# A change to a kernel

A Trainium2 kernel in Tile for eight cores. Each change is traced through the code before it is run; then its result is given, and at the end why.

## The inputs

From the reference program:

~~~python
D_MODEL = 2048
BATCH = 1
SEQ = 256
DEPTH = 1
CHUNK = 64
D_MIX = D_MODEL
D_A = D_MIX // 2
D_B = D_MIX - D_A
GROUP_DIM = 64
N_GROUPS_A = D_A // GROUP_DIM
N_GROUPS_B = D_B // GROUP_DIM
CONV_A_WIDTH = 3
CONV_B_WIDTH = 31
D_IN = 3 * D_A + 2 * D_B
D_FF = 4 * D_MODEL
EPS = 1e-6
HEAD_DIM = 128
H_A = 4
H_B = 6
H_C = 6
N_HEADS = H_A + H_B + H_C
H_SOFT = H_B + H_C
MIX_WIDTH = N_HEADS * HEAD_DIM
N_BRANCH = 3
D_FF_2 = -(-(8 * D_MODEL) // (3 * 256)) * 256
Q_BLOCK = 128
MOBA_BLOCK = 256
MOBA_TOPK = 3
MOBA_Q_CHUNK = 32
DILATIONS = ((128, 1), (512, 4), (2048, 16))
BAND_BLOCK = 128
N_BUCKETS = 32
MAX_DISTANCE = 2048
RMS_EPS = 1e-6
NEG_INF = -1e30
_drawn_inputs = setup_float32
def setup_float32(seed=0):
    out = dict(first_inputs(seed))
    for name, value in second_inputs(seed + 1).items():
        if name != "x":
            out[name + "_2"] = value
    return out
def setup_float32(seed=0):
    import zlib
    import numpy as np
    out = dict(_drawn_inputs(seed))
    spreads = {}
    factors = {'ln_b_gain': 5.358,
     'ln_b_bias': 6.458,
     'mix_post_gain': 3.519,
     'mlp_pre_gain': 4.043,
     'mlp_post_gain': 4.452,
     'g_mix_2': 8.0,
     'q_gain_2': 8.0,
     'k_gain_2': 8.0,
     'g_ffn_2': 6.31}
    for name, (base, spread) in spreads.items():
        noise = np.random.default_rng([zlib.crc32(name.encode()), seed]).standard_normal(out[name].shape)
        drawn = base * np.exp(spread * noise) if base else spread * noise
        out[name] = __import__('jax').numpy.asarray(drawn.astype(out[name].dtype))
    for name, factor in factors.items():
        out[name] = (out[name] * factor).astype(out[name].dtype)
    return out
def setup_inputs():
    return {k: jnp.asarray(v).astype(jnp.bfloat16) for k, v in setup_float32(0).items()}
~~~

## The kernel

This version passes the check below. Parts that the changes do not touch are left out, as marked.

~~~python
import math
import ml_dtypes
import numpy as np
import concourse.bass as bass
from concourse import mybir
AF = mybir.ActivationFunctionType
OP = mybir.AluOpType
BF = mybir.dt.bfloat16
F32 = mybir.dt.float32
HF = mybir.dt.float16
AX = mybir.AxisListType
ALL8 = [list(range(8))]
EPS = 1e-6
OWN = ("core_a", "core_b", "hbm")
RING = 31
def input_shard_spec():
    return {
        "conv_a_w": (None, None, OWN),
        "conv_b_w": (None, None, OWN),
        "conv_b_bias": (None, OWN),
        "w_out": (None, None, OWN),
        "ln_b_gain": (None, OWN),
# ... lines 23 to 32 left out
def bucket_of(d):
    if d < 16:
        return d
    return min(31, 16 + int(math.log(d / 16.0) / math.log(2048 / 16.0) * 16))
# ... lines 37 to 45 left out
        mult = (1 if d <= 128 else 0) + (1 if d % 4 == 0 else 0) + (1 if d % 16 == 0 else 0)
# ... lines 47 to 52 left out
def kernel(tc, ins, outs):
    nc = tc.nc
    V, S, T, P, SY = nc.vector, nc.scalar, nc.tensor, nc.gpsimd, nc.sync
# ... lines 56 to 64 left out
    def sync_after(inst, dep):
        tc.add_manual_dep(
            inst.ins, dep.ins.name,
            mybir.DependencyInfo(mybir.DependencyClass.Sync, mybir.DependencyReason.DATA),
            reason="paced load",
        )
    from contextlib import ExitStack
    table = {"load": None, "users": []}
    def order_after(inst, dep):
        tc.add_manual_dep(
            inst, dep.name,
            mybir.DependencyInfo(mybir.DependencyClass.NoSync, mybir.DependencyReason.SCHED_ONLY),
            reason="activation table",
        )
    def ACT(**kw):
        a = S.activation(**kw)
        if table["load"] is not None:
            order_after(a.ins, table["load"])
        table["users"].append(a.ins)
        return a
    def act_set(i):
        load = mybir.InstLoadActFuncSet(
            act_func_set_id=i, name=nc.get_next_instruction_name(), engine=mybir.EngineType.Activation,
            ins=[], outs=[])
        S.add_instruction(load)
        for u in table["users"]:
            order_after(load, u)
        table["load"], table["users"] = load, []
    with ExitStack() as es:
        es.enter_context(tc.manual_schedule(engines={
            mybir.EngineType.PE, mybir.EngineType.Activation, mybir.EngineType.SP}))
        cst = es.enter_context(tc.tile_pool(name="cst", bufs=1))
        act = es.enter_context(tc.tile_pool(name="act", bufs=1))
        sm = es.enter_context(tc.tile_pool(name="sm", bufs=2))
        wp = es.enter_context(tc.tile_pool(name="wp", bufs=RING))
        mm = es.enter_context(tc.tile_pool(name="mm", bufs=5, space=bass.MemoryType.PSUM))
        mi = es.enter_context(tc.tile_pool(name="mi", bufs=3, space=bass.MemoryType.PSUM))
        dr = es.enter_context(tc.tile_pool(name="dr", bufs=1, space=bass.MemoryType.DRAM))
        def acc(parts=128, n=256):
            return mm.tile([parts, n], F32, tag="mm", name="mmt")
        def misc(parts=128, n=256, dt=F32):
            return mi.tile([parts, n], dt, tag="mi", name="mit")
        def fs(nm):
            return sm.tile([128, 256], F32, tag="f", name=nm, bufs=10)
        def bs(nm, dt=BF):
            return sm.tile([128, 256], dt, tag="b", name=nm, bufs=8)
        def rsq(o, i, scale=1.0, bias=None, power=-0.5):
            ACT(out=o, in_=i, func=AF.Ln, scale=scale, bias=0.0 if bias is None else bias[:o.shape[0], :])
            return ACT(out=o, in_=o, func=AF.Exp, scale=power)
        def tt(eng, o, a, b, op):
            return eng.tensor_tensor(out=o, in0=a, in1=b, op=op)
        def bc(ap2, n):
            return ap2.unsqueeze(1).to_broadcast([128, n, ap2.shape[-1]])
        def ring(nm, dt=BF):
            return wp.tile([128, 8, 256], dt, tag="w", name=nm)
        def flat(t):
            return t[:].rearrange("p a b -> p (a b)")
        def wload(ap, after=None, w=256, rows=128):
            t = ring("wt")
            d = SY.dma_start(out=t[:rows, :, :w], in_=ap)
            if after is not None:
                sync_after(d, after)
            return t
# ... lines 128 to 130 left out
        identb = cst.tile([128, 128], BF, name="identb")
        S.dma_start(out=identb[:], in_=c_identb[:, :])
        rowsA = sm.tile([64, 128], BF, name="rowsA", bufs=1)
        rowsB = sm.tile([64, 128], BF, name="rowsB", bufs=1)
        v16 = lambda nm, n: ins[nm][0].rearrange("(a p) -> a p", p=128)
        S.dma_start(out=rowsA[0:16, :], in_=v16("mix_pre_gain", 16))
        S.dma_start(out=rowsA[16:47, :], in_=ins["conv_b_w"][0])
        S.dma_start(out=rowsA[47:50, :], in_=ins["conv_a_w"][0])
        identf = cst.tile([128, 128], F32, name="identf")
        P.dma_start(out=identf[:], in_=c_ident[:, :])
        epsc = cst.tile([128, 1], F32, name="epsc")
        V.memset(epsc[:], EPS)
        onesb = cst.tile([128, 128], BF, name="onesb")
        V.memset(onesb[:], 1.0)
        onesf = cst.tile([128, 128], F32, name="onesf")
# ... lines 146 to 163 left out
        rowsC = sm.tile([12, 128], BF, name="rowsC", bufs=1)
        P.dma_start(out=rowsC[:], in_=ins["q_gain_2"][0])
        relb = sm.tile([32, 12], BF, name="relb", bufs=1)
        S.dma_start(out=relb[:], in_=ins["rel_bias_2"][:, :])
        oneh = sm.tile([32, 512], BF, name="oneh", bufs=1)
        S.dma_start(out=oneh[:], in_=c_onehot[:, :])
        addc = sm.tile([12, 512], F32, tag="r5", name="addc", bufs=1)
        S.dma_start(out=addc[:], in_=c_addc[:, :])
        tbs = cst.tile([12, 512], BF, name="tbs")
# ... lines 173 to 175 left out
        wup = [wload(wu_v[n % 2, n // 2]) for n in range(5)]
        wd_v = ins["w_down"][0].rearrange("(r i p) n -> i p r n", i=8, p=128)
        vecT = cst.tile([128, 50], F32, name="vecT")
        vecB = cst.tile([128, 53], F32, name="vecB")
        vecC = cst.tile([128, 12], F32, name="vecC")
        g_pre, cbw, caw = vecT[:, 0:16], vecT[:, 16:47], vecT[:, 47:50]
        cbb, ln_g, ln_b, post1 = vecB[:, 0:1], vecB[:, 1:2], vecB[:, 2:3], vecB[:, 3:5]
        g_mlp, g_mix, post2, gffn, kgain = vecB[:, 5:21], vecB[:, 21:37], vecB[:, 37:39], vecB[:, 39:41], vecB[:, 41:53]
        def vec_transpose(dst, src, n):
            pA = misc(128, n, BF)
            T.transpose(pA[:], src[0:n, :], identb[0:n, 0:n])
            V.tensor_copy(dst[:], pA[:])
        sqj = flat(ring("sqj"))
        xss = sm.tile([128, 2], F32, name="xss")
        xr = sm.tile([128, 2], F32, name="xr")
        xT = act.tile([128, 2, 8, 256], BF, name="xT")
# ... lines 192 to 197 left out
        for a in range(2):
            for q in range(2):
                pt = mi.tile([128, 8, 128], BF, tag="mi", name="ptx")
# ... lines 201 to 211 left out
        Rx = cst.tile([128, 256], F32, tag="R", name="Rx", bufs=2)
        V.tensor_copy(Rx[:], pR[:])
        for k in range(16):
            V.scalar_tensor_tensor(out=uT[k % 2][:, k // 2, :], in0=xT[:, k % 2, k // 2, :], scalar=g_pre[:, k:k + 1],
                                   in1=Rx[:], op0=OP.mult, op1=OP.mult)
        x_own = cst.tile([128, 2, 256], F32, tag="own", name="x_own", bufs=2)
        V.tensor_copy(x_own[:], xT[:, :, bass.ds(pidv, 1), :].rearrange("p i o t -> p i (o t)"))
        dgt = [ring("dgw%d" % i)[:].rearrange("p a (b c) -> p (a b) c", c=128) for i in range(3)]
        dgw = [dgt[j // 16][:, j % 16, :] for j in range(34)]
        for j in range(34):
# ... lines 222 to 229 left out
        gpad = sm.tile([128, 286], HF, name="gpad", bufs=1)
# ... lines 231 to 234 left out
        cvp = sm.tile([128, 258], HF, name="cvp", bufs=1)
# ... lines 236 to 244 left out
        pcb = acc()
# ... lines 246 to 250 left out
        AGP = "R p f -> S p R f"
        AGS = "R p f -> S (R p) f"
        def send(cc, sem, dst, src, **kw):
            inc = cc.remote_dma_broadcast_einops(dst, src, remote_sem=sem, **kw)
            cc.wait_inc(sem, inc, acquire=[dst])
        def stat_row(sqs):
            pr = misc(1, 256)
            for n, s in enumerate(sqs):
                T.matmul(pr[:], lhsT=onesb[:, 0:1], rhs=s, start=n == 0, stop=n == len(sqs) - 1)
            row = sm.tile([1, 256], F32, tag="row", name="row")
            V.tensor_copy(row[:], pr[:])
            return row
        def gain_mul(o, i, g, n):
            if n % 8 in (3, 5, 7):
                V.tensor_scalar(out=o, in0=i, scalar1=g, scalar2=None, op0=OP.mult)
            else:
                ACT(out=o, in_=i, func=AF.Copy, scale=g)
        def sigmoid(x):
            e = fs("sge")
            V.tensor_scalar(out=e[:], in0=x[:], scalar1=-80.0, scalar2=None, op0=OP.max)
            ACT(out=e[:], in_=e[:], func=AF.Exp, scale=-1.0)
            ACT(out=e[:], in_=e[:], func=AF.Ln, bias=1.0)
            ACT(out=e[:], in_=e[:], func=AF.Exp, scale=-1.0)
            return e
        def stat_sum(dst):
            ps = misc()
            T.matmul(ps[:], lhsT=onesf[0:8, :], rhs=dst[:], start=True, stop=True)
            return ps
        def rms_from(ps, nm):
            r = cst.tile([128, 256], F32, tag="R", name=nm, bufs=2)
            rsq(r[:], ps[:], 1.0 / 2048, epsc)
            return r
        yas = bs("yas", HF)
        tt(V, yas[:], pca[:], bR[:], OP.mult)
        gcs = bs("gcs", HF)
        ACT(out=gcs[:], in_=pcb[:], func=AF.Identity, bias=cbb)
        gsq = bs("gsq")
        ACT(out=gsq[:], in_=pcb[:], func=AF.Square, bias=cbb)
        gf = fs("gf")
        ACT(out=gf[:], in_=pcb[:], func=AF.Identity, bias=cbb)
        act_set(6)
        yd = ring("yd", HF)
        ybd = ring("ybd", HF)
        lst = cst.tile([8, 512], F32, name="lst")
        with tc.collective(replica_groups=ALL8, shared_outs=[yd[:], ybd[:], lst[:]], sems=3) as cc:
            prl = misc(1, 512)
            T.matmul(prl[:, 0:256], lhsT=onesb[:, 0:1], rhs=gcs[:], start=True, stop=True)
            T.matmul(prl[:, 256:512], lhsT=onesb[:, 0:1], rhs=gsq[:], start=True, stop=True)
            lrow = sm.tile([1, 512], F32, tag="r5", name="lrow", bufs=1)
            e1a = V.tensor_scalar(out=lrow[:], in0=prl[:], scalar1=1.0 / 1024, scalar2=None, op0=OP.mult)
            send(cc, cc.sems[0], lst[:], lrow[:], repeat=AGS)
            send(cc, cc.sems[1], yd[:], yas[:], repeat=AGP)
            pl = misc(128, 512)
            T.matmul(pl[:], lhsT=onesf[0:8, :], rhs=lst[:], start=True, stop=True)
            lv = fs("lv")
            ACT(out=lv[:], in_=pl[:, 0:256], func=AF.Square)
            lt = fs("lt")
            tt(V, lt[:], gf[:], pl[:, 0:256], OP.subtract)
            tt(V, lv[:], pl[:, 256:512], lv[:], OP.subtract)
            V.tensor_scalar(out=lv[:], in0=lv[:], scalar1=0.0, scalar2=EPS, op0=OP.max, op1=OP.add)
            rsq(lv[:], lv[:])
            tt(V, lt[:], lt[:], lv[:], OP.mult)
            V.tensor_scalar(out=lt[:], in0=lt[:], scalar1=ln_g, scalar2=ln_b, op0=OP.mult, op1=OP.add)
            sl = sigmoid(lt)
            ybs = bs("ybs", HF)
            wup += [wload(wu_v[n % 2, n // 2], after=e1a) for n in range(5, 8)]
            wdn = [wload(wd_v[0], after=e1a)]
            e1b = tt(V, ybs[:], lt[:], sl[:], OP.mult)
            send(cc, cc.sems[2], ybd[:], ybs[:], repeat=AGP)
            wdn += [wload(wd_v[i], after=e1b) for i in (1, 2)]
        def two_piece(wt, rhs, m):
            p = acc()
            for i in range(2):
                for r in range(8):
                    T.matmul(p[:], lhsT=wt[i][:, r, m * 128:(m + 1) * 128], rhs=rhs(i, r),
                             start=(i == 0 and r == 0), stop=(i == 1 and r == 7))
            return p
        od = [ring("od%d" % m, HF) for m in range(2)]
        zd = [ring("zd%d" % i, HF) for i in range(8)]
        ost = cst.tile([8, 256], F32, tag="st", name="ost", bufs=3)
        hst = cst.tile([8, 256], F32, tag="st", name="hst", bufs=3)
        go = sm.tile([128, 2, 256], HF, name="go", bufs=1)
        with tc.collective(replica_groups=ALL8, shared_outs=[od[0][:], od[1][:], ost[:]], sems=3) as cc:
# ... lines 334 to 340 left out
            for m in range(2):
# ... lines 342 to 344 left out
                sqs.append(sq[:])
                e2a = V.tensor_scalar(out=go[:, m, :], in0=p[:], scalar1=post1[:, m:m + 1], scalar2=None, op0=OP.mult)
                if m == 0:
                    send(cc, cc.sems[0], od[0][:], go[:, 0, :], repeat=AGP)
            wdn += [wload(wd_v[i], after=e2a) for i in (3, 4)]
            row = stat_row(sqs)
            send(cc, cc.sems[2], ost[:], row[:], repeat=AGS)
            send(cc, cc.sems[1], od[1][:], go[:, 1, :], repeat=AGP)
            Ro = rms_from(stat_sum(ost), "Ro")
            Ro16 = bs("Ro16", HF)
            V.tensor_copy(Ro16[:], Ro[:])
            hT = act.tile([128, 2, 8, 256], HF, name="hT")
            hg = act.tile([128, 2, 8, 256], HF, tag="hg", name="hg")
            for i in range(2):
                for r in range(0, 8, 2):
                    t = sm.tile([128, 2, 256], HF, tag="ht", name="ht")
# ... lines 361 to 365 left out
            h_own = cst.tile([128, 2, 256], F32, tag="own", name="h_own", bufs=2)
            tt(P, h_own[:], go[:], bc(Ro[:], 2), OP.mult)
            tt(P, h_own[:], h_own[:], x_own[:], OP.add)
            hsq = sm.tile([128, 2, 256], BF, tag="hsq", name="hsq", bufs=1)
            tt(P, hsq[:], h_own[:], h_own[:], OP.mult)
        dtb = dr.tile([12, 32 * 513], BF, name="dtb")
        dtw = SY.dma_start(out=dtb[:, :].rearrange("h (q i) -> h q i", i=513)[:, :, 0:512],
                     in_=tbs[:].unsqueeze(1).to_broadcast([12, 32, 512]))
        sync_after(dtw, e2a)
        bias = [cst.tile([128, 256], BF, name="bias%d" % g) for g in range(4)]
        s0 = bass.ds(255 - pid * 32, 256)
        SY.dma_start(out=bias[0][:], in_=c_stick[:, s0])
# ... lines 378 to 381 left out
        gq16 = cst.tile([128, 16], F32, name="gq16")
        gk16 = cst.tile([128, 16], F32, name="gk16")
        ex16 = cst.tile([128, 16], F32, name="ex16")
# ... lines 385 to 389 left out
        V.tensor_scalar(out=gq16[:, 4:16], in0=vecC[:, 0:12], scalar1=128 ** -0.5, scalar2=None, op0=OP.mult)
        gq = cst.tile([128, 2], F32, name="gq")
        gk = cst.tile([128, 2], F32, name="gk")
        exq = cst.tile([128, 2], F32, name="exq")
# ... lines 394 to 396 left out
        with tc.collective(replica_groups=ALL8, shared_outs=[z[:] for z in zd] + [hst[:]], sems=9) as cc:
            zev = []
            def up_done(p, mt):
                zs = bs("zs", HF)
                rl = fs("rl")
                V.scalar_tensor_tensor(out=rl[:], in0=p[:], scalar=0.0, in1=R2[:], op0=OP.max, op1=OP.mult)
                zev.append(ACT(out=zs[:], in_=rl[:], func=AF.Square))
                if mt in (1, 3, 5):
                    wdn.append(wload(wd_v[5 + mt // 2], after=zev[-1]))
                send(cc, cc.sems[mt], zd[mt][:], zs[:], repeat=AGP)
            for b in range(4):
                ps = [acc() for _ in range(2)]
                if b == 0:
                    order = [(i, r, m) for i in range(2) for r in range(8) for m in range(2)]
                else:
                    order = [(i, r, m) for m in range(2) for i in range(2) for r in range(8)]
                for (i, r, m) in order:
                    T.matmul(ps[m][:], lhsT=wup[2 * b + i][:, r, m * 128:(m + 1) * 128], rhs=hg[:, i, r, :],
                             start=(i == 0 and r == 0), stop=(i == 1 and r == 7))
                    if b == 0 and (i, r, m) == (0, 5, 1):
                        row = stat_row([hsq[:, 0, :], hsq[:, 1, :]])
                        send(cc, cc.sems[8], hst[:], row[:], repeat=AGS)
                    if b == 0 and (i, r, m) == (1, 6, 1):
                        R2 = rms_from(stat_sum(hst), "R2")
                    if i == 1 and r == 7:
                        up_done(ps[m], 2 * b + m)
        w2v = ins["w_in_2"][0].rearrange("(r i p) (s n) -> s i p r n", i=2, p=128, n=2048)
        own = bass.ds(pid * 256, 256)
        wk, wq, wv = [[wload(w2v[s_, i][:, :, own], after=zev[7]) for i in range(2)] for s_ in (1, 0, 2)]
        w2g = ins["w_in_2"][0].rearrange("(r i p) (s n) -> s i p r n", i=2, p=128, n=2048)
        wg = [[wload(w2g[3, i][:, :, own], after=zev[7]) for i in range(2)]]
        fd = [ring("fd%d" % m, HF) for m in range(2)]
        fst = cst.tile([8, 256], F32, tag="st", name="fst", bufs=3)
        hst2 = cst.tile([8, 256], F32, tag="st", name="hst2", bufs=3)
        gz = sm.tile([128, 2, 256], HF, name="gz", bufs=1)
        with tc.collective(replica_groups=ALL8, shared_outs=[fd[0][:], fd[1][:], fst[:]], sems=3) as cc:
            pz = [acc() for _ in range(2)]
            for m, i in [(m, i) for i in range(4) for m in range(2)] + [(m, i) for m in range(2) for i in range(4, 8)]:
                if True:
                    for r in range(8):
                        T.matmul(pz[m][:], lhsT=wdn[i][:, r, m * 128:(m + 1) * 128], rhs=zd[i][:, r, :],
                                 start=(i == 0 and r == 0), stop=(i == 7 and r == 7))
            sqs = []
            for m in range(2):
                sq = bs("sq")
                ACT(out=sq[:], in_=pz[m][:], func=AF.Square)
                sqs.append(sq[:])
                e4a = V.tensor_scalar(out=gz[:, m, :], in0=pz[m][:], scalar1=post2[:, m:m + 1], scalar2=None, op0=OP.mult)
                if m == 0:
                    send(cc, cc.sems[0], fd[0][:], gz[:, 0, :], repeat=AGP)
            row = stat_row(sqs)
            send(cc, cc.sems[2], fst[:], row[:], repeat=AGS)
            send(cc, cc.sems[1], fd[1][:], gz[:, 1, :], repeat=AGP)
            wg += [[wload(w2g[4 + b, i][:, :, own], after=e4a) for i in range(2)] for b in range(2)]
            Rz = rms_from(stat_sum(fst), "Rz")
            Rz16 = bs("Rz16", HF)
            V.tensor_copy(Rz16[:], Rz[:])
            hm = act.tile([128, 2, 8, 256], HF, tag="hg", name="hm")
            for i in range(2):
                for r in range(0, 8, 2):
                    t = sm.tile([128, 2, 256], HF, tag="ht", name="ht")
# ... lines 458 to 462 left out
            h2_own = cst.tile([128, 2, 256], F32, tag="own", name="h2_own", bufs=2)
            tt(P, h2_own[:], gz[:], bc(Rz[:], 2), OP.mult)
            tt(P, h2_own[:], h2_own[:], h_own[:], OP.add)
            hsq2 = sm.tile([128, 2, 256], BF, tag="hsq", name="hsq2", bufs=1)
            tt(P, hsq2[:], h2_own[:], h2_own[:], OP.mult)
        kd = [ring("kd%d" % i, HF) for i in range(2)]
        vd = [ring("vd%d" % i) for i in range(2)]
        qd = cst.tile([128, 8, 2, 32], HF, name="qd")
        ksend = sm.tile([128, 2, 256], HF, name="ksend", bufs=1)
        vsend = sm.tile([128, 2, 256], BF, name="vsend", bufs=1)
        qsend = sm.tile([128, 8, 2, 32], HF, name="qsend", bufs=1)
        with tc.collective(replica_groups=ALL8,
                           shared_outs=[kd[0][:], kd[1][:], vd[0][:], vd[1][:], qd[:], hst2[:]], sems=6) as cc:
            def hmr(i, r):
                return hm[:, i, r, :]
            pk = [acc() for _ in range(4)]
            for i in range(2):
                for r in range(8):
                    for m in range(4):
                        T.matmul(pk[m][:], lhsT=(wk, wq)[m // 2][i][:, r, (m % 2) * 128:(m % 2 + 1) * 128],
                                 rhs=hmr(i, r), start=(i == 0 and r == 0), stop=(i == 1 and r == 7))
                    if (i, r) == (0, 5):
                        row = stat_row([hsq2[:, 0, :], hsq2[:, 1, :]])
                        send(cc, cc.sems[5], hst2[:], row[:], repeat=AGS)
            R3 = rms_from(stat_sum(hst2), "R3")
            pcol = misc(128, 2)
            for a in range(2):
                T.matmul(pcol[:, a:a + 1], lhsT=hst2[:, a * 128:(a + 1) * 128], rhs=onesf[0:8, 0:1],
                         start=True, stop=True)
            r3c = cst.tile([128, 2], F32, name="r3c")
            rsq(r3c[:], pcol[:], 1.0 / 2048, epsc)
            def headnorm(items, view, sends):
                st = []
                for (p, m, gain, dst) in items:
                    a = fs("hn")
                    tt(V, a[:], p[:], R3[:], OP.mult)
                    s = bs("hs")
                    ACT(out=s[:], in_=a[:], func=AF.Square)
                    st.append((a, s))
                rrs = []
                for n, (p, m, gain, dst) in enumerate(items):
                    pss = misc()
                    T.matmul(pss[:], lhsT=onesb[:], rhs=st[n][1][:], start=True, stop=True)
                    rr = fs("hr")
                    ACT(out=rr[:], in_=pss[:], func=AF.Ln, scale=1.0 / 128, bias=epsc[:])
                    rrs.append(rr)
                for n, (p, m, gain, dst) in enumerate(items):
                    rr = rrs[n]
                    ACT(out=rr[:], in_=rr[:], func=AF.Exp, scale=exq[:, m:m + 1])
                    V.scalar_tensor_tensor(out=dst, in0=view(st[n][0][:]), scalar=gain[:, m:m + 1], in1=view(rr[:]),
                                           op0=OP.mult, op1=OP.mult)
                    if sends:
                        sends[n]()
            headnorm([(pk[0], 0, gk, ksend[:, 0, :]), (pk[1], 1, gk, ksend[:, 1, :])], lambda a: a, [
                lambda: send(cc, cc.sems[0], kd[0][:], ksend[:, 0, :], repeat=AGP),
                lambda: send(cc, cc.sems[1], kd[1][:], ksend[:, 1, :], repeat=AGP)])
            headnorm([(pk[2], 0, gq, qsend[:, :, 0, :]), (pk[3], 1, gq, qsend[:, :, 1, :])],
                     lambda a: a.rearrange("p (s q) -> p s q", q=32), [])
            send(cc, cc.sems[4], qd[:], qsend[:], rearrange="R p S h q -> S p R h q")
            for a in range(2):
                pv = acc()
                for i in range(2):
                    for r in range(8):
                        T.matmul(pv[:], lhsT=hm[:, i, r, a * 128:(a + 1) * 128], rhs=wv[i][:, r, :],
                                 start=(i == 0 and r == 0), stop=(i == 1 and r == 7))
                e5 = ACT(out=vsend[:, a, :], in_=pv[:], func=AF.Copy, scale=r3c[:, a:a + 1])
                send(cc, cc.sems[2 + a], vd[a][:], vsend[:, a, :], repeat=AGP)
        wb_v = ins["w_branch_2"][0].rearrange("(i r p) n -> i p r n", p=128, r=8)
        wb = [wload(wb_v[i], after=e5) for i in range(2)]
        wo2_v = ins["w_out_2"][0].rearrange("(r i p) n -> i p r n", i=2, p=128)
        wo2 = [wload(wo2_v[i], after=e5) for i in range(2)]
        gate = [[None, None] for _ in range(3)]
        gin = {}
        def gate_mm(b):
            for m in range(2):
                p = two_piece(wg[b], hmr, m)
                a = fs("ga")
                tt(V, a[:], p[:], R3[:], OP.mult)
                gin[b, m] = a
        def gate_act(b):
            for m in range(2):
                e = sigmoid(gin[b, m])
                g = cst.tile([128, 256], BF, name="gate%d%d" % (b, m))
                V.tensor_copy(g[:], e[:])
                gate[b][m] = g
        aos = [sm.tile([128, 8, 32], BF, name="aos%d" % x, bufs=1) for x in range(2)]
# ... lines 549 to 551 left out
        def att_scores(g):
            ps = misc()
            for j in range(4):
                T.matmul(ps[32 * j:32 * j + 32, :], lhsT=qd[:, 2 * g + j // 2, j % 2, :],
                         rhs=kd[j % 2][:, 2 * g + j // 2, :], start=True, stop=True)
            z = sm.tile([128, 256], F32, tag="az", name="az", bufs=4)
            tt(V, z[:], ps[:], bias[g][:], OP.add)
            zs_[g] = z
        def att_stick():
# ... lines 561 to 570 left out
            tot = sm.tile([128, 1], F32, tag="tot", name="tot")
# ... lines 572 to 577 left out
        def att_soft(g):
            z = zs_[g]
            mx = sm.tile([128, 1], F32, tag="mx", name="mx", bufs=3)
            V.tensor_reduce(out=mx[:], in_=z[:], axis=AX.X, op=OP.max, negate=True)
            e = fs("ae")
            den = sm.tile([128, 1], F32, tag="den", name="den", bufs=3)
            ACT(out=e[:], in_=z[:], func=AF.Exp, bias=mx[:], accum_out=den[:])
            V.reciprocal(den[:], den[:])
            pn = bs("pn")
            V.tensor_scalar(out=pn[:], in0=e[:], scalar1=den[:], scalar2=None, op0=OP.mult)
            pns[g] = pn
        def att_out(g):
            pn = pns[g]
            pt = misc(128, 256, BF)
            for k in range(2):
                T.transpose(pt[:, k * 128:(k + 1) * 128], pn[:, k * 128:(k + 1) * 128], identb[:])
            pT = bs("pT")
            V.tensor_copy(pT[:], pt[:])
            po = misc(128, 128)
            for j in range(4):
                R, h = 2 * g + j // 2, j % 2
                for k in range(2):
                    T.matmul(po[:, 32 * j:32 * j + 32], lhsT=vd[k][:, R, h * 128:(h + 1) * 128],
                             rhs=pT[:, k * 128 + 32 * j:k * 128 + 32 * j + 32], start=k == 0, stop=k == 1)
            return ACT(out=aos[g // 2][:, 4 * (g % 2):4 * (g % 2) + 4, :],
                in_=po[:].rearrange("p (j q) -> p j q", q=32), func=AF.Copy)
        with tc.collective(replica_groups=ALL8, shared_outs=[aod[0][:], aod[1][:]], sems=2) as cc:
# ... lines 605 to 610 left out
            att_soft(3)
            gate_act(0)
            gate_mm(1)
            att_out(1)
            att_out(0)
            send(cc, cc.sems[0], aod[0][:], aos[0][:].rearrange("p j q -> p (j q)"), repeat=AGP)
            att_out(2)
            e6 = att_out(3)
            send(cc, cc.sems[1], aod[1][:], aos[1][:].rearrange("p j q -> p (j q)"), repeat=AGP)
            gate_act(1)
# ... lines 621 to 623 left out
        gu = []
        def gu_load(b, s_, after):
            w = 256 if b < 2 else 192
            cols = bass.ds(pid * 704 + b * 256, w)
            if s_ == 0:
                gu.append([])
            gu[b].append([wload(gu_v[s_, i][:, :, cols], w=w, after=after) for i in range(2)])
# ... lines 631 to 633 left out
        xst = cst.tile([8, 256], F32, tag="st", name="xst", bufs=3)
        heads = [range(0, 4), range(4, 10), range(10, 16)]
        with tc.collective(replica_groups=ALL8, shared_outs=[md[0][:], md[1][:], xd[0][:], xd[1][:], xst[:]],
                           sems=5) as cc:
            for m in range(2):
                terms = []
                for b in range(3):
                    p = acc()
                    hs = heads[b]
                    for hd in hs:
                        rhs = aod[hd // 8][:].rearrange("p r (j q) -> p j r q", q=32)[:, hd % 8]
                        T.matmul(p[:].rearrange("p (r q) -> p r q", q=32), lhsT=wb[hd // 8][:, hd % 8, m * 128:(m + 1) * 128],
                                 rhs=rhs, start=hd == hs[0], stop=hd == hs[-1])
                    t = fs("bt")
                    tt(V, t[:], p[:], gate[b][m][:], OP.mult)
                    terms.append(t)
                tt(V, terms[0][:], terms[0][:], terms[1][:], OP.add)
                ms = bs("ms")
                e7 = tt(V, ms[:], terms[0][:], terms[2][:], OP.add)
                send(cc, cc.sems[m], md[m][:], ms[:], repeat=AGP)
            gu_load(0, 1, e7)
            x2 = cst.tile([128, 2, 256], F32, tag="own", name="x2", bufs=2)
            px = [acc() for _ in range(2)]
# ... lines 657 to 669 left out
                sqs.append(sq[:])
            row = stat_row(sqs)
            send(cc, cc.sems[4], xst[:], row[:], repeat=AGS)
        for b in range(1, 3):
            for s_ in range(2):
                gu_load(b, s_, e8)
        ad = [ring("ad%d" % i) for i in range(6)]
        R4 = None
        x2tok = cst.tile([128, 2, 256], F32, tag="own", name="x2tok", bufs=2)
        with tc.collective(replica_groups=ALL8, shared_outs=[a[:] for a in ad], sems=6) as cc:
            for b in range(3):
# ... lines 681 to 695 left out
                for m in range(2):
# ... lines 697 to 700 left out
                    uR = fs("uR")
                    tt(V, uR[:n, :], ps[1, m][:], R4[:n, :], OP.mult)
                    az = bs("azs")
                    tt(V, az[:n, :], uR[:n, :], gR[:n, :], OP.mult)
                    i = 2 * b + m
                    send(cc, cc.sems[i], ad[i][:n], az[:n, :], repeat=AGP)
                if b == 0:
                    for a in range(2):
                        pxt = misc()
                        for m in range(2):
                            T.transpose(pxt[:, m * 128:(m + 1) * 128], x2[:, m, a * 128:(a + 1) * 128], identf[:])
                        V.tensor_copy(x2tok[:, a, :], pxt[:])
        d2_v = ins["w_down_2"][0].rearrange("(r k) n -> k r n", k=704)
        wd2 = [wload(d2_v[i * 128:(i + 1) * 128]) for i in range(5)] + [wload(d2_v[640:704], rows=64)]
        outd = [ring("outd%d" % a) for a in range(2)]
        with tc.collective(replica_groups=ALL8, shared_outs=[outd[0][:], outd[1][:]], sems=2) as cc:
            for a in range(2):
                p = acc()
                for i in range(6):
                    kk = 128 if i < 5 else 64
                    for r in range(8):
                        T.matmul(p[:], lhsT=ad[i][:kk, r, a * 128:(a + 1) * 128], rhs=wd2[i][:kk, r, :],
                                 start=(i == 0 and r == 0), stop=(i == 5 and r == 7))
                os_ = bs("os")
                tt(V, os_[:], p[:], x2tok[:, a, :], OP.add)
                send(cc, cc.sems[a], outd[a][:], os_[:], repeat=AGP)
                SY.dma_start(out=out[0, a * 128:(a + 1) * 128, :].rearrange("p (r n) -> p r n", r=8), in_=outd[a][:])
~~~

## The check

Each version is built for the chip and then run in the instruction-level simulator with its race detector on. The run must end, and the outputs must be finite and agree with the reference within bounds. A version can fail by a data race, a semaphore race, a deadlock, NaN or inf, wrong values, a read of memory that it has not written, or a refusal by the build. The simulator fills memory that was never written with NaN and refuses most reads of bytes that still belong to an earlier tile. Tile gives a tile its slot at its first write; tiles of one tag take their slots in the order in which the code first writes them, while other ready work may be reordered; a deadlock over slots is found when the kernel is built.

## Change 1, to the kernel above

~~~diff
--- before.py
+++ after.py
@@ -108,9 +108,11 @@
             return sm.tile([128, 256], F32, tag="f", name=nm, bufs=10)
         def bs(nm, dt=BF):
             return sm.tile([128, 256], dt, tag="b", name=nm, bufs=8)
+        rlast = [None]
         def rsq(o, i, scale=1.0, bias=None, power=-0.5):
             ACT(out=o, in_=i, func=AF.Ln, scale=scale, bias=0.0 if bias is None else bias[:o.shape[0], :])
-            return ACT(out=o, in_=o, func=AF.Exp, scale=power)
+            rlast[0] = ACT(out=o, in_=o, func=AF.Exp, scale=power)
+            return rlast[0]
         def tt(eng, o, a, b, op):
             return eng.tensor_tensor(out=o, in0=a, in1=b, op=op)
         def bc(ap2, n):
@@ -181,6 +183,10 @@
         g_pre, cbw, caw = vecT[:, 0:16], vecT[:, 16:47], vecT[:, 47:50]
         cbb, ln_g, ln_b, post1 = vecB[:, 0:1], vecB[:, 1:2], vecB[:, 2:3], vecB[:, 3:5]
         g_mlp, g_mix, post2, gffn, kgain = vecB[:, 5:21], vecB[:, 21:37], vecB[:, 37:39], vecB[:, 39:41], vecB[:, 41:53]
+        def warm(n, rhs):
+            p = misc()
+            for _ in range(n):
+                T.matmul(p[:], lhsT=identb[:], rhs=rhs, start=True, stop=True)
         def vec_transpose(dst, src, n):
             pA = misc(128, n, BF)
             T.transpose(pA[:], src[0:n, :], identb[0:n, 0:n])
@@ -214,6 +220,7 @@
         for k in range(16):
             V.scalar_tensor_tensor(out=uT[k % 2][:, k // 2, :], in0=xT[:, k % 2, k // 2, :], scalar=g_pre[:, k:k + 1],
                                    in1=Rx[:], op0=OP.mult, op1=OP.mult)
+        warm(14, xT[:, 0, 0, :])
         x_own = cst.tile([128, 2, 256], F32, tag="own", name="x_own", bufs=2)
         V.tensor_copy(x_own[:], xT[:, :, bass.ds(pidv, 1), :].rearrange("p i o t -> p i (o t)"))
         dgt = [ring("dgw%d" % i)[:].rearrange("p a (b c) -> p (a b) c", c=128) for i in range(3)]
@@ -286,36 +293,40 @@
         ACT(out=gcs[:], in_=pcb[:], func=AF.Identity, bias=cbb)
         gsq = bs("gsq")
         ACT(out=gsq[:], in_=pcb[:], func=AF.Square, bias=cbb)
-        gf = fs("gf")
-        ACT(out=gf[:], in_=pcb[:], func=AF.Identity, bias=cbb)
-        act_set(6)
         yd = ring("yd", HF)
         ybd = ring("ybd", HF)
         lst = cst.tile([8, 512], F32, name="lst")
         with tc.collective(replica_groups=ALL8, shared_outs=[yd[:], ybd[:], lst[:]], sems=3) as cc:
             prl = misc(1, 512)
             T.matmul(prl[:, 0:256], lhsT=onesb[:, 0:1], rhs=gcs[:], start=True, stop=True)
-            T.matmul(prl[:, 256:512], lhsT=onesb[:, 0:1], rhs=gsq[:], start=True, stop=True)
+            prs = misc(1, 256)
+            T.matmul(prs[:], lhsT=onesb[:, 0:1], rhs=gsq[:], start=True, stop=True)
             lrow = sm.tile([1, 512], F32, tag="r5", name="lrow", bufs=1)
-            e1a = V.tensor_scalar(out=lrow[:], in0=prl[:], scalar1=1.0 / 1024, scalar2=None, op0=OP.mult)
+            ACT(out=lrow[:, 0:256], in_=prl[:, 0:256], func=AF.Copy, scale=1.0 / 1024)
+            e1a = V.tensor_scalar(out=lrow[:, 256:512], in0=prs[:], scalar1=1.0 / 1024, scalar2=None, op0=OP.mult)
+            warm(10, gcs[:])
             send(cc, cc.sems[0], lst[:], lrow[:], repeat=AGS)
             send(cc, cc.sems[1], yd[:], yas[:], repeat=AGP)
-            pl = misc(128, 512)
-            T.matmul(pl[:], lhsT=onesf[0:8, :], rhs=lst[:], start=True, stop=True)
+            gf = fs("gf")
+            ACT(out=gf[:], in_=pcb[:], func=AF.Identity, bias=cbb)
+            act_set(6)
+            pl, pl2 = misc(), misc()
+            T.matmul(pl[:], lhsT=onesf[0:8, :], rhs=lst[:, 0:256], start=True, stop=True)
+            T.matmul(pl2[:], lhsT=onesf[0:8, :], rhs=lst[:, 256:512], start=True, stop=True)
             lv = fs("lv")
-            ACT(out=lv[:], in_=pl[:, 0:256], func=AF.Square)
+            ACT(out=lv[:], in_=pl[:], func=AF.Square)
             lt = fs("lt")
-            tt(V, lt[:], gf[:], pl[:, 0:256], OP.subtract)
-            tt(V, lv[:], pl[:, 256:512], lv[:], OP.subtract)
+            tt(V, lt[:], gf[:], pl[:], OP.subtract)
+            tt(V, lv[:], pl2[:], lv[:], OP.subtract)
             V.tensor_scalar(out=lv[:], in0=lv[:], scalar1=0.0, scalar2=EPS, op0=OP.max, op1=OP.add)
             rsq(lv[:], lv[:])
+            act_set(18)
             tt(V, lt[:], lt[:], lv[:], OP.mult)
-            V.tensor_scalar(out=lt[:], in0=lt[:], scalar1=ln_g, scalar2=ln_b, op0=OP.mult, op1=OP.add)
-            sl = sigmoid(lt)
-            ybs = bs("ybs", HF)
             wup += [wload(wu_v[n % 2, n // 2], after=e1a) for n in range(5, 8)]
             wdn = [wload(wd_v[0], after=e1a)]
-            e1b = tt(V, ybs[:], lt[:], sl[:], OP.mult)
+            ybs = bs("ybs", HF)
+            e1b = ACT(out=ybs[:], in_=lt[:], func=AF.Silu, scale=ln_g, bias=ln_b)
+            act_set(6)
             send(cc, cc.sems[2], ybd[:], ybs[:], repeat=AGP)
             wdn += [wload(wd_v[i], after=e1b) for i in (1, 2)]
         def two_piece(wt, rhs, m):
@@ -346,11 +357,14 @@
                 e2a = V.tensor_scalar(out=go[:, m, :], in0=p[:], scalar1=post1[:, m:m + 1], scalar2=None, op0=OP.mult)
                 if m == 0:
                     send(cc, cc.sems[0], od[0][:], go[:, 0, :], repeat=AGP)
+            warm(4, go[:, 0, :])
             wdn += [wload(wd_v[i], after=e2a) for i in (3, 4)]
             row = stat_row(sqs)
             send(cc, cc.sems[2], ost[:], row[:], repeat=AGS)
             send(cc, cc.sems[1], od[1][:], go[:, 1, :], repeat=AGP)
+            warm(6, go[:, 1, :])
             Ro = rms_from(stat_sum(ost), "Ro")
+            warm(12, go[:, 1, :])
             Ro16 = bs("Ro16", HF)
             V.tensor_copy(Ro16[:], Ro[:])
             hT = act.tile([128, 2, 8, 256], HF, name="hT")
@@ -367,7 +381,7 @@
             tt(P, h_own[:], go[:], bc(Ro[:], 2), OP.mult)
             tt(P, h_own[:], h_own[:], x_own[:], OP.add)
             hsq = sm.tile([128, 2, 256], BF, tag="hsq", name="hsq", bufs=1)
-            tt(P, hsq[:], h_own[:], h_own[:], OP.mult)
+            ACT(out=hsq[:], in_=h_own[:], func=AF.Square)
         dtb = dr.tile([12, 32 * 513], BF, name="dtb")
         dtw = SY.dma_start(out=dtb[:, :].rearrange("h (q i) -> h q i", i=513)[:, :, 0:512],
                      in_=tbs[:].unsqueeze(1).to_broadcast([12, 32, 512]))
@@ -404,27 +418,32 @@
                 if mt in (1, 3, 5):
                     wdn.append(wload(wd_v[5 + mt // 2], after=zev[-1]))
                 send(cc, cc.sems[mt], zd[mt][:], zs[:], repeat=AGP)
-            for b in range(4):
-                ps = [acc() for _ in range(2)]
-                if b == 0:
-                    order = [(i, r, m) for i in range(2) for r in range(8) for m in range(2)]
-                else:
-                    order = [(i, r, m) for m in range(2) for i in range(2) for r in range(8)]
-                for (i, r, m) in order:
-                    T.matmul(ps[m][:], lhsT=wup[2 * b + i][:, r, m * 128:(m + 1) * 128], rhs=hg[:, i, r, :],
+            def up_mm(b, order):
+                for n, (i, r, m) in enumerate(order):
+                    T.matmul(pu[b][m][:], lhsT=wup[2 * b + i][:, r, m * 128:(m + 1) * 128], rhs=hg[:, i, r, :],
                              start=(i == 0 and r == 0), stop=(i == 1 and r == 7))
-                    if b == 0 and (i, r, m) == (0, 5, 1):
+                    if b == 0 and n == 23:
                         row = stat_row([hsq[:, 0, :], hsq[:, 1, :]])
                         send(cc, cc.sems[8], hst[:], row[:], repeat=AGS)
-                    if b == 0 and (i, r, m) == (1, 6, 1):
-                        R2 = rms_from(stat_sum(hst), "R2")
-                    if i == 1 and r == 7:
-                        up_done(ps[m], 2 * b + m)
+            pu = {0: [acc() for _ in range(2)], 1: [acc() for _ in range(2)]}
+            seq = [[(i, r, m) for i in range(2) for r in range(8)] for m in range(2)]
+            up_mm(0, [(i, r, m) for i in range(2) for r in range(8) for m in range(2)])
+            up_mm(1, seq[0])
+            R2 = rms_from(stat_sum(hst), "R2")
+            up_done(pu[0][0], 0)
+            up_done(pu[0][1], 1)
+            up_mm(1, seq[1])
+            up_done(pu[1][0], 2)
+            up_done(pu[1][1], 3)
+            for b in range(2, 4):
+                pu[b] = [acc() for _ in range(2)]
+                for m in range(2):
+                    up_mm(b, seq[m])
+                    up_done(pu[b][m], 2 * b + m)
         w2v = ins["w_in_2"][0].rearrange("(r i p) (s n) -> s i p r n", i=2, p=128, n=2048)
         own = bass.ds(pid * 256, 256)
         wk, wq, wv = [[wload(w2v[s_, i][:, :, own], after=zev[7]) for i in range(2)] for s_ in (1, 0, 2)]
         w2g = ins["w_in_2"][0].rearrange("(r i p) (s n) -> s i p r n", i=2, p=128, n=2048)
-        wg = [[wload(w2g[3, i][:, :, own], after=zev[7]) for i in range(2)]]
         fd = [ring("fd%d" % m, HF) for m in range(2)]
         fst = cst.tile([8, 256], F32, tag="st", name="fst", bufs=3)
         hst2 = cst.tile([8, 256], F32, tag="st", name="hst2", bufs=3)
@@ -447,8 +466,10 @@
             row = stat_row(sqs)
             send(cc, cc.sems[2], fst[:], row[:], repeat=AGS)
             send(cc, cc.sems[1], fd[1][:], gz[:, 1, :], repeat=AGP)
-            wg += [[wload(w2g[4 + b, i][:, :, own], after=e4a) for i in range(2)] for b in range(2)]
+            warm(6, gz[:, 1, :])
             Rz = rms_from(stat_sum(fst), "Rz")
+            warm(12, gz[:, 1, :])
+            wg = [[wload(w2g[3 + b, i][:, :, own], after=rlast[0]) for i in range(2)] for b in range(3)]
             Rz16 = bs("Rz16", HF)
             V.tensor_copy(Rz16[:], Rz[:])
             hm = act.tile([128, 2, 8, 256], HF, tag="hg", name="hm")
@@ -464,7 +485,7 @@
             tt(P, h2_own[:], gz[:], bc(Rz[:], 2), OP.mult)
             tt(P, h2_own[:], h2_own[:], h_own[:], OP.add)
             hsq2 = sm.tile([128, 2, 256], BF, tag="hsq", name="hsq2", bufs=1)
-            tt(P, hsq2[:], h2_own[:], h2_own[:], OP.mult)
+            ACT(out=hsq2[:], in_=h2_own[:], func=AF.Square)
         kd = [ring("kd%d" % i, HF) for i in range(2)]
         vd = [ring("vd%d" % i) for i in range(2)]
         qd = cst.tile([128, 8, 2, 32], HF, name="qd")
@@ -481,10 +502,12 @@
                     for m in range(4):
                         T.matmul(pk[m][:], lhsT=(wk, wq)[m // 2][i][:, r, (m % 2) * 128:(m % 2 + 1) * 128],
                                  rhs=hmr(i, r), start=(i == 0 and r == 0), stop=(i == 1 and r == 7))
-                    if (i, r) == (0, 5):
+                    if (i, r) == (1, 5):
+                        ph3 = stat_sum(hst2)
+                    if (i, r) == (0, 6):
                         row = stat_row([hsq2[:, 0, :], hsq2[:, 1, :]])
                         send(cc, cc.sems[5], hst2[:], row[:], repeat=AGS)
-            R3 = rms_from(stat_sum(hst2), "R3")
+            R3 = rms_from(ph3, "R3")
             pcol = misc(128, 2)
             for a in range(2):
                 T.matmul(pcol[:, a:a + 1], lhsT=hst2[:, a * 128:(a + 1) * 128], rhs=onesf[0:8, 0:1],
@@ -513,18 +536,22 @@
                                            op0=OP.mult, op1=OP.mult)
                     if sends:
                         sends[n]()
-            headnorm([(pk[0], 0, gk, ksend[:, 0, :]), (pk[1], 1, gk, ksend[:, 1, :])], lambda a: a, [
-                lambda: send(cc, cc.sems[0], kd[0][:], ksend[:, 0, :], repeat=AGP),
-                lambda: send(cc, cc.sems[1], kd[1][:], ksend[:, 1, :], repeat=AGP)])
-            headnorm([(pk[2], 0, gq, qsend[:, :, 0, :]), (pk[3], 1, gq, qsend[:, :, 1, :])],
-                     lambda a: a.rearrange("p (s q) -> p s q", q=32), [])
-            send(cc, cc.sems[4], qd[:], qsend[:], rearrange="R p S h q -> S p R h q")
-            for a in range(2):
+            def v_mm(a):
                 pv = acc()
                 for i in range(2):
                     for r in range(8):
                         T.matmul(pv[:], lhsT=hm[:, i, r, a * 128:(a + 1) * 128], rhs=wv[i][:, r, :],
                                  start=(i == 0 and r == 0), stop=(i == 1 and r == 7))
+                return pv
+            pv0 = v_mm(0)
+            headnorm([(pk[0], 0, gk, ksend[:, 0, :]), (pk[1], 1, gk, ksend[:, 1, :])], lambda a: a, [
+                lambda: send(cc, cc.sems[0], kd[0][:], ksend[:, 0, :], repeat=AGP),
+                lambda: send(cc, cc.sems[1], kd[1][:], ksend[:, 1, :], repeat=AGP)])
+            pv1 = v_mm(1)
+            headnorm([(pk[2], 0, gq, qsend[:, :, 0, :]), (pk[3], 1, gq, qsend[:, :, 1, :])],
+                     lambda a: a.rearrange("p (s q) -> p s q", q=32), [])
+            send(cc, cc.sems[4], qd[:], qsend[:], rearrange="R p S h q -> S p R h q")
+            for a, pv in enumerate((pv0, pv1)):
                 e5 = ACT(out=vsend[:, a, :], in_=pv[:], func=AF.Copy, scale=r3c[:, a:a + 1])
                 send(cc, cc.sems[2 + a], vd[a][:], vsend[:, a, :], repeat=AGP)
         wb_v = ins["w_branch_2"][0].rearrange("(i r p) n -> i p r n", p=128, r=8)
@@ -586,13 +613,16 @@
             pn = bs("pn")
             V.tensor_scalar(out=pn[:], in0=e[:], scalar1=den[:], scalar2=None, op0=OP.mult)
             pns[g] = pn
-        def att_out(g):
+        pTs = [None] * 4
+        def att_tr(g):
             pn = pns[g]
             pt = misc(128, 256, BF)
             for k in range(2):
                 T.transpose(pt[:, k * 128:(k + 1) * 128], pn[:, k * 128:(k + 1) * 128], identb[:])
-            pT = bs("pT")
-            V.tensor_copy(pT[:], pt[:])
+            pTs[g] = bs("pT")
+            V.tensor_copy(pTs[g][:], pt[:])
+        def att_out(g):
+            pT = pTs[g]
             po = misc(128, 128)
             for j in range(4):
                 R, h = 2 * g + j // 2, j % 2
@@ -611,8 +641,12 @@
             att_soft(3)
             gate_act(0)
             gate_mm(1)
+            att_tr(1)
+            att_tr(0)
+            att_tr(2)
             att_out(1)
             att_out(0)
+            att_tr(3)
             send(cc, cc.sems[0], aod[0][:], aos[0][:].rearrange("p j q -> p (j q)"), repeat=AGP)
             att_out(2)
             e6 = att_out(3)
@@ -636,7 +670,7 @@
         with tc.collective(replica_groups=ALL8, shared_outs=[md[0][:], md[1][:], xd[0][:], xd[1][:], xst[:]],
                            sems=5) as cc:
             for m in range(2):
-                terms = []
+                ms = bs("ms")
                 for b in range(3):
                     p = acc()
                     hs = heads[b]
@@ -644,12 +678,15 @@
                         rhs = aod[hd // 8][:].rearrange("p r (j q) -> p j r q", q=32)[:, hd % 8]
                         T.matmul(p[:].rearrange("p (r q) -> p r q", q=32), lhsT=wb[hd // 8][:, hd % 8, m * 128:(m + 1) * 128],
                                  rhs=rhs, start=hd == hs[0], stop=hd == hs[-1])
-                    t = fs("bt")
+                    t = bs("bt", HF)
                     tt(V, t[:], p[:], gate[b][m][:], OP.mult)
-                    terms.append(t)
-                tt(V, terms[0][:], terms[0][:], terms[1][:], OP.add)
-                ms = bs("ms")
-                e7 = tt(V, ms[:], terms[0][:], terms[2][:], OP.add)
+                    if b == 0:
+                        t0 = t
+                    elif b == 1:
+                        t1 = bs("bt1", HF)
+                        tt(V, t1[:], t0[:], t[:], OP.add)
+                    else:
+                        e7 = tt(V, ms[:], t1[:], t[:], OP.add)
                 send(cc, cc.sems[m], md[m][:], ms[:], repeat=AGP)
             gu_load(0, 1, e7)
             x2 = cst.tile([128, 2, 256], F32, tag="own", name="x2", bufs=2)
@@ -670,9 +707,9 @@
                 sqs.append(sq[:])
             row = stat_row(sqs)
             send(cc, cc.sems[4], xst[:], row[:], repeat=AGS)
-        for b in range(1, 3):
-            for s_ in range(2):
-                gu_load(b, s_, e8)
+        for s_ in range(2):
+            gu_load(1, s_, e8)
+        d2_v = ins["w_down_2"][0].rearrange("(r k) n -> k r n", k=704)
         ad = [ring("ad%d" % i) for i in range(6)]
         R4 = None
         x2tok = cst.tile([128, 2, 256], F32, tag="own", name="x2tok", bufs=2)
@@ -701,8 +738,15 @@
                     uR = fs("uR")
                     tt(V, uR[:n, :], ps[1, m][:], R4[:n, :], OP.mult)
                     az = bs("azs")
-                    tt(V, az[:n, :], uR[:n, :], gR[:n, :], OP.mult)
+                    eaz = tt(V, az[:n, :], uR[:n, :], gR[:n, :], OP.mult)
                     i = 2 * b + m
+                    if i == 1:
+                        for s_ in range(2):
+                            gu_load(2, s_, eaz)
+                    elif i == 3:
+                        wd2 = [wload(d2_v[n * 128:(n + 1) * 128], after=eaz) for n in range(4)]
+                    elif i == 4:
+                        wd2 += [wload(d2_v[512:640], after=eaz), wload(d2_v[640:704], rows=64)]
                     send(cc, cc.sems[i], ad[i][:n], az[:n, :], repeat=AGP)
                 if b == 0:
                     for a in range(2):
@@ -710,18 +754,18 @@
                         for m in range(2):
                             T.transpose(pxt[:, m * 128:(m + 1) * 128], x2[:, m, a * 128:(a + 1) * 128], identf[:])
                         V.tensor_copy(x2tok[:, a, :], pxt[:])
-        d2_v = ins["w_down_2"][0].rearrange("(r k) n -> k r n", k=704)
-        wd2 = [wload(d2_v[i * 128:(i + 1) * 128]) for i in range(5)] + [wload(d2_v[640:704], rows=64)]
-        outd = [ring("outd%d" % a) for a in range(2)]
-        with tc.collective(replica_groups=ALL8, shared_outs=[outd[0][:], outd[1][:]], sems=2) as cc:
-            for a in range(2):
-                p = acc()
+        outd = [ring("outd0")[:]] + [flat(ring("outd%d" % n))[:, 0:1024].rearrange("p (r n) -> p r n", r=8) for n in (1, 2)]
+        with tc.collective(replica_groups=ALL8, shared_outs=outd, sems=3) as cc:
+            for a, c0, cn in ((0, 0, 256), (1, 0, 128), (1, 128, 128)):
+                p = acc(128, cn)
                 for i in range(6):
                     kk = 128 if i < 5 else 64
                     for r in range(8):
-                        T.matmul(p[:], lhsT=ad[i][:kk, r, a * 128:(a + 1) * 128], rhs=wd2[i][:kk, r, :],
+                        T.matmul(p[:], lhsT=ad[i][:kk, r, a * 128:(a + 1) * 128], rhs=wd2[i][:kk, r, c0:c0 + cn],
                                  start=(i == 0 and r == 0), stop=(i == 5 and r == 7))
-                os_ = bs("os")
-                tt(V, os_[:], p[:], x2tok[:, a, :], OP.add)
-                send(cc, cc.sems[a], outd[a][:], os_[:], repeat=AGP)
-                SY.dma_start(out=out[0, a * 128:(a + 1) * 128, :].rearrange("p (r n) -> p r n", r=8), in_=outd[a][:])
+                os_ = sm.tile([128, cn], BF, tag="os%d" % cn, name="os")
+                tt(V, os_[:], p[:], x2tok[:, a, c0:c0 + cn], OP.add)
+                n = a + (c0 > 0)
+                send(cc, cc.sems[n], outd[n], os_[:], repeat=AGP)
+                SY.dma_start(out=out[0, a * 128:(a + 1) * 128, :].rearrange("p (r n) -> p r n", r=8)[:, :, c0:c0 + cn],
+                             in_=outd[n])
~~~

### Trace

1. Hunks in order.
- `rlast` records the last `Exp` of `rsq`.
- `warm` writes one unread `mi` PSUM tile with n matmuls. It is called with counts 14, 10, 4, 6, 12, 6 and 12.
- Layer norm stage: `prl` is split into `prl`/`prs` and `pl` into `pl`/`pl2`. `lrow` is written half by ACT and half by VectorE. `gf` and `act_set(6)` move into the collective. The sigmoid becomes one `AF.Silu` between `act_set(18)` and `act_set(6)`.
- `hsq` and `hsq2` move from GpSimd to ACT.
- The up projection is regrouped through `up_mm`, with tiles `pu` on tag `mm`.
- All six `wg` loads come after `rlast[0]`.
- Key/value stage: `ph3` is computed early and `v_mm` moves ahead of the head norms.
- `att_out` is split into `att_tr` and `att_out`.
- Branch terms become fp16 tiles on tag `b`.
- `gu_load(2, ...)` and `wd2` move into the last feed-forward loop.
- The output goes out in three pieces with three semaphores.

2. `warm`: is its operand written, and can its slot stall? `identb` is loaded before. `xT[:, 0, 0, :]` is read by `uT` just before, `gcs` is written by ACT, and `go` and `gz` halves are written before each call. bf16 stationary with fp16 moving already occurs in `T.matmul(prl..., lhsT=onesb, rhs=gcs)`. The output is [128,256] fp32, 1 KiB in one bank. Every matmul has `start=True`, so stale bits do not matter. Nothing reads the tile, so its slot is released at its last matmul, on PE itself.

3. Layer norm PSUM with three `mi` slots: `prl`, `prs` and warm's `p` fill them. `pl` and `pl2` need two slots back. `p` frees after its own matmuls, `prl` after the ACT copy, and `prs` after `e1a`. None of those three depends on `pl`, so no cycle forms. ACT and VectorE read different tiles, hence different banks.

4. `lrow`: halves 0:256 and 256:512 cover all 512 columns before `send(... lrow[:] ...)`, which depends on both writers. Tag `r5` is shared with `addc`, bufs 1. The first writer of `lrow` is now ACT, which must wait for the last reader of `addc`. That reader lies in left-out lines. It was already emitted before `lrow` under the same tag, so the new wait points backwards.

5. Does moving `gf` hold `pcb` too long? `pcb` is one of five `mm` banks, and its last reader is now the `Identity` after two sends. The next printed `acc()` to run is that of `pu`, much later. ACT waits only on `pcb` and an `f` slot there.

6. Silu arithmetic. Before: y = lt·ln_g + ln_b, then y·sigmoid(y). After: `func=AF.Silu, scale=ln_g, bias=ln_b` gives Silu(lt·ln_g + ln_b), the same value. Both operands are [128,1] fp32 columns of `vecB`, legal pointer operands. The preceding `Exp` of `rsq` is emitted before `act_set(18)`, and the next `Exp`/`Ln` comes after `act_set(6)`. ACT is in the manually scheduled set, and `order_after` ties users to loads. Does set 18 contain Silu? The printed lines do not show it, and the Trainium skill's ScalarE activation page warns that a missing function yields a wrong value silently. This stays an open point, not evidence of a fault.

7. `lv`: `tt(V, lv[:], pl2[:], lv[:], OP.subtract)` has one PSUM input, as does `lt` with `pl`. The PSUM page of the Trainium skill allows one tensor input from PSUM on VectorE, so both are legal.

8. Up projection. Call 0 runs 32 matmuls, n=0 at (0,0,0) and n=31 at (1,7,1). At n=23, (1,3,1), `stat_row` reads both `hsq` halves, written by ACT from `h_own`, and sends through semaphore 8. Then 16 matmuls of `pu[1][0]`, then `R2 = rms_from(stat_sum(hst), "R2")`, and only then `up_done(..., 0)`. So `R2` is bound before its first use. `pu[0]` plus `pu[1]` take four banks and `pu[2][0]` the fifth. `pu[2][1]` needs `pu[0][0]`, freed by the VectorE read in `up_done(0)`, already emitted. The last call is `up_done(pu[3][1], 7)`; semaphores 0 to 7 are each used once. `zev` reaches index 7 and `wdn` gains 5, 6, 7 at mt 1, 3, 5.

9. `hsq` on ACT: could ACT block on work behind it? `h_own` needs `go`, `Ro` and `x_own`; `Ro` is made by earlier ACT instructions. `hsq2` likewise needs `Rz`, earlier on ACT. Tag `hsq` has one buffer, and `hsq`'s reader `stat_row` is far before `hsq2`.

10. `wg`: SP is in program order. The loads wait on the `Rz` exponential, which needs `fst` traffic from matmuls over `wdn` and `zd`. Those eight `wdn` loads precede `wk` on SP, so nothing needed for `Rz` sits behind `wg`. Live ring tiles near there: 6 for `wk`,`wq`,`wv`, 2 `fd`, 16 for `wdn` and `zd`, total 24 of 31. With the six `wg` it is 30 even before `zd` frees.

11. Key/value stage: `pk` holds four `mm` banks and `pv0` the fifth. `pv1` waits for `pk[0]`, freed by `tt(V, a[:], p[:], R3[:])`. `R3` needs `ph3`, computed on PE at (1,5), before `v_mm(0)`; its row is sent at (0,6). The first key head norm is emitted before `v_mm(1)`, so its small matmuls precede the blocked one. No cycle.

12. `att_tr(1)`, `(0)`, `(2)`: all four `pns` were already needed by consecutive `att_out` calls, so they exist. Each transpose takes one `mi` slot, freed by a copy into tag `b`. Four `pn` plus at most four `pT` is eight slots, and each copied `pT` frees its `pn`. `att_tr(3)` precedes `att_out(3)`.

13. Branch terms, per m: writes are t0, t(b=1), t1, t(b=2), `ms`; each is read after being written. Peak live is small. fp16 keeps more mantissa than the bf16 result.

14. Last feed-forward loop. At i=1, `gu_load(2, s_, eaz)` runs for s_ 0 and 1, appending `gu[2]` before b=2 reads it. The comprehension's `n` is local, so `az[:n, :]` keeps its size. `wd2` gets 4 tiles at i=3 and 2 at i=4, making 6. Ring: 2 `xd`, 6 `ad`, 12 `gu` and 6 `wd2` total 26 at most. `eaz` at i=1 needs only `gu[0]`; at i=3 only `gu[1]`.

15. Output: pieces (0,0,256), (1,0,128), (1,128,128) give n = 0, 1, 2. Views `[:, 0:1024]` become [128,8,128], matching `out[...][:, :, c0:c0+cn]`. `os256` and `os128` add 1.5 KiB of SBUF; the full total cannot be formed because lines are left out.

16. Forecast: no printed line yields a cycle, a stale read or a changed value. The riskiest new access is `pu[2][1]` reusing a bank, closed by `up_done(pu[0][0], 0)` emitted earlier. Residual risks are the set behind `act_set(18)` and the 1.5 KiB of space. A pass is expected.

Verdict before the run: it passes the check (chance of passing: 76 in 100).

### Result

The version passed the check.

## Why change 1 passed

A near version read memory that it had not written, or went out of bounds:

~~~text
concourse.bass_interp.WorkerFailure: Worker process crashed during simulation: 1 (exit code 1), 2 (exit code 1), 3 (exit code 1), 5 (exit code 1), 6 (exit code 1), 8 (exit code 1)
Worker 1 raised RuntimeError: Attempt to read data for sbuf tensor gz_941 (id: 143) accessed memory that's uninitialized
(The other workers' errors are in this exception's `raised`, and on stderr.)
~~~

From that version to this one:

~~~diff
--- before.py
+++ after.py
@@ -457,5 +457,4 @@
                                  start=(i == 0 and r == 0), stop=(i == 7 and r == 7))
             sqs = []
-            warm(3, gz[:, 0, :])
             for m in range(2):
                 sq = bs("sq")
~~~

The place that broke in the near version is the operand of `warm`. Its product is never read, but the matmul still reads `rhs`, so those bytes need an earlier writer.

`gz` is a fresh tile, `sm.tile([128, 2, 256], HF, name="gz", bufs=1)`. Its only writer is `e4a = V.tensor_scalar(out=gz[:, m, :], in0=pz[m][:], ...)`, run for m = 0 and 1. In this version `warm(6, gz[:, 1, :])` and `warm(12, gz[:, 1, :])` both come after that loop, so each has a traced writer to wait for. The same holds for `go`: `e2a` writes both halves in its loop before `warm(4, go[:, 0, :])`.

The near version had one line more, `warm(3, gz[:, 0, :])`, between `sqs = []` and `for m in range(2):`. At that point nothing has written `gz`, so no dependency can hold the matmuls back until the data exists. The message names exactly that tile: `sbuf tensor gz_941 ... accessed memory that's uninitialized`. Removing the line is the whole difference, and this version passed.

The rule is the stated check, for plain matmuls like those of `warm`: a read of `rhs` from memory that was never written is a failure, and the simulator enforces it even when the result is thrown away.

On a chip. No chip run of this version is shown, and a pass in the simulator leaves that open.

The trace in hindsight. Step 2 decided it: "`go` and `gz` halves are written before each call" is the fact the near version lacked, though the step quoted neither writer. Step 16 ranked `pu[2][1]` as the riskiest access, while the near run shows the `warm` operand was a place that really broke.

One sentence is false. Step 3 ends with "ACT and VectorE read different tiles, hence different banks", which holds for `prl` and `prs` but not for `pl`: `ACT(out=lv[:], in_=pl[:], func=AF.Square)` and `tt(V, lt[:], gf[:], pl[:], OP.subtract)` both read it. It did no harm, since Tile serializes two engines on one bank of a tile.

The pass settles one doubt: the 1.5 KiB of step 15 fits. Step 12 (that all `pns` exist) and step 4 (the last reader of `addc`) rested on left-out lines.

To carry over. When matmuls whose product is thrown away are added to keep an engine busy, check that each operand slice has a writer earlier in the code, since the read counts even though the result does not.
